# A change to a kernel

A Trainium2 kernel in raw Bass. Each change is traced through the code before it is run; then its result is given, and at the end why.

## The inputs

From the reference program:

~~~python
D_MODEL = 1024
BATCH = 1
SEQ = 256
DEPTH = 2
N_BRANCH = 4
A_HEADS = 4
A_HEAD_DIM = 128
A_WIDTH = A_HEADS * A_HEAD_DIM
IDX_HEADS = 4
IDX_DIM = 64
TOPK_MAX = 256
CB_WIDTH = 512
CB_CONV = 31
CC_WIDTH = 512
CC_CONV = 3
SB_HEADS = 4
SB_HEAD_DIM = 128
SB_WIDTH = SB_HEADS * SB_HEAD_DIM
D_FF = 2816
FFN_CONV = 3
ROPE_THETA = 500000.0
ROT_FRACTION_DIV = 4
BLOCK_Q = 128
NORM_EPS = 1e-6
SPLIT_SIZES = (A_WIDTH, A_WIDTH, A_WIDTH, IDX_HEADS * IDX_DIM, IDX_DIM, IDX_HEADS,
               2 * CB_WIDTH, 3 * CC_WIDTH, 3 * SB_WIDTH, N_BRANCH * D_MODEL)
N_IN = sum(SPLIT_SIZES)
RMS_EPS = 1e-6
Q_BLOCK = 128
MLA_HEADS = 4
MLA_NOPE = 64
MLA_ROPE = 32
MLA_V = 64
MLA_Q_LORA = 256
MLA_KV_LORA = 128
MLA_WIDTH = MLA_HEADS * MLA_V
ROPE_THETA_2 = 10000.0
GDN_HEADS = 4
GDN_DK = 128
GDN_DV = 128
GDN_CONV = 4
GDN_CHUNK = 64
GDN_WIDTH = GDN_HEADS * GDN_DV
MOBA_HEADS = 4
MOBA_DH = 64
MOBA_BLOCK = 256
MOBA_TOPK = 3
MOBA_WIDTH = MOBA_HEADS * MOBA_DH
T5_BUCKETS = 32
def setup_inputs(seed=0):
    out = dict(first_inputs(seed))
    for name, value in second_inputs(seed + 1).items():
        if name != "x":
            out[name + "_2"] = value
    return out
def setup_inputs(seed=0):
    import zlib
    import numpy as np
    out = dict(_drawn_inputs(seed))
    spreads = {}
    factors = {'g_qa': 6.894,
     'g_ka': 6.419,
     'cb_ln_b': 5.441,
     'norm_w_2': 8.0,
     'mla_q_norm_2': 8.0,
     'mla_w_uq_2': 2.901,
     'mla_kv_norm_2': 8.0,
     'gdn_norm_w_2': 8.0,
     't5_table_2': 4.911,
     'final_norm_w_2': 2.782}
    for name, (base, spread) in spreads.items():
        noise = np.random.default_rng([zlib.crc32(name.encode()), seed]).standard_normal(out[name].shape)
        drawn = base * np.exp(spread * noise) if base else spread * noise
        out[name] = __import__('jax').numpy.asarray(drawn.astype(out[name].dtype))
    for name, factor in factors.items():
        out[name] = (out[name] * factor).astype(out[name].dtype)
    return out
~~~

## The kernel

This version passes the check below. Parts that the changes do not touch are left out, as marked.

~~~python
from contextlib import ExitStack
import numpy as np
import concourse.bass as bass
from concourse import mybir
F32 = mybir.dt.float32
F32R = mybir.dt.float32r
I32 = mybir.dt.int32
ALU = mybir.AluOpType
ACT = mybir.ActivationFunctionType
AX = mybir.AxisListType
P = 128
S = 256
# ... lines 13 to 59 left out
MIX_PLAN = {
# ... lines 61 to 63 left out
        "indexer": [28, 51, 67, 67, 67, 67, 67, 67, 80, 80, 80, 80, 80, 88, 104, 105, 105, 105, 105, 107],
# ... lines 65 to 97 left out
        self.sems, self.table, self.bank, self.left = sems, {}, {}, {}
# ... lines 99 to 102 left out
    def up(self, name):
        self.count[name] += 1
        return self.sems[name], 1
    def now(self, name):
        return self.sems[name], self.count[name]
    def put(self, name, *key):
        self.table[key] = self.now(name)
    def at(self, *key):
        return self.table.get(key, (None, 0)) if self.first else self.table[key]
# ... lines 112 to 117 left out
SEMS = ("hi.a", "lo.v", "first.p", "second.p", "init.v",
        "norm.a", "norm.v", "norm.g", "norm.p", "mix.a", "mix.v", "ffn.a", "ffn.v", "two.a", "two.v",
        "tables.v", "tables.a", "tables.p", "conv.p", "conv.a", "conv.v", "conv.g",
        "indexer.p", "indexer.a", "indexer.v", "indexer.g", "sparse.p", "sparse.a", "sparse.v", "sparse.g",
# ... lines 122 to 125 left out
def build(nc, a, out):
    ctx = ExitStack()
    with ctx:
# ... lines 129 to 162 left out
        def part1(o, n):
            assert o + n <= 18568
            return w1[:, o:o + n]
        def part2(o, n):
            return w2[:, o:o + n]
        def c4(ap):
            return ap.rearrange("p (c s) -> p c s", s=S)
        def flat(ap):
            return ap.rearrange("p c s -> p (c s)")
        def heads(ap, n=4):
            return ap.rearrange("p (h d) -> p h d", h=n)
        def two(ap):
            return ap.rearrange("p (c s) -> p c s", c=2)
        def blocks(ap):
            return ap.rearrange("p (t n) -> p t n", t=2)
        def cols(h):
# ... lines 179 to 185 stand in the diff
        sv = blocks(part1(7560, 1024))
        lk0 = c4(part1(8584, 1024))
        lk1 = part1(9608, 512).rearrange("p (h s) -> p h s", s=P)
        glup = part1(10120, 1144).rearrange("p (c s) -> p c s", c=4)
        cacc = c4(part1(11264, 1024))
        ccp = part1(12288, 1032).rearrange("p (c s) -> p c s", c=4)
        gbS, yc = c4(part1(13320, 1024)), c4(part1(14344, 1024))
        toepS = part1(13320, 512)[0:4]
        rt = blocks(part1(14344, 192))
        gains = part1(15368, 640)
        mer1 = c4(part1(16008, 2048))
        qk = [heads(A1, 8), heads(B1, 8)]
# ... lines 198 to 200 left out
        wk, rl = c4(part1(18056, 512)), lk0
        csc = c4(part1(10120, 1024))
# ... lines 203 to 217 left out
        qm = [heads(b[:, 0:384]) for b in (bufA, bufB)]
        km = [heads(b[:, 384:768]) for b in (bufA, bufB)]
# ... lines 220 to 234 left out
        half_rows = [slice(0, 64), slice(64, P)]
# ... lines 236 to 259 left out
        pk, nk, r3 = (th(cell(8)) for _ in range(3))
# ... lines 261 to 267 left out
        up, now, put, at = V.up, V.now, V.put, V.at
# ... lines 269 to 280 left out
        def bc(ap, shape, ax=1):
            return ap.unsqueeze(ax).to_broadcast(shape)
# ... lines 283 to 337 left out
        class Banks:
            def __init__(self):
                self.turn, self.held = {"m": 0, "s": 0}, [None] * 8
            def take(self, e, kind, *key):
                b = self.turn[kind] % 4 + (4 if kind == "s" else 0)
                self.turn[kind] += 1
                for left in V.left.get(self.held[b], {}).values():
                    e.wait_ge(*left)
                self.held[b], V.bank[key] = key, b
                return banks[b]
        def bank(*key):
            return banks[V.bank.get(key, 0)]
        def leave(name, *key):
            V.left.setdefault(key, {})[name] = now(name)
        def tensor(e):
            ps = Banks()
            def group(o, pairs, start=True, stop=True):
                for i, (l_, r_) in enumerate(pairs):
                    done = e.matmul(o, l_, r_, start=start and i == 0, stop=stop and i == len(pairs) - 1)
                return done
            def turn(o, i_):
                n = i_.shape[0]
                return e.transpose(o, i_, ident[0:n, 0:n])
# ... lines 361 to 430 left out
            def norm_p(name, l):
                e.wait_ge(DMA["id"], 16)
                for tb in range(2):
                    for g in range(2):
                        bk = ps.take(e, "s", "nT", name, l, tb, g)
                        for i in range(4):
                            c = 4 * (i // 2) + 2 * g + i % 2
                            if i % 2 == 0:
                                e.wait_ge(*at("xn", name, l, tb, c // 2))
                            done = turn(bk[:, cols(i)], xn[:, tb, cols(c)])
                        done.then_inc(*up("norm.p"))
# ... lines 442 to 454 stand in the diff
                    e.wait_ge(*at(tag, "probs", l, tb))
                    for kb in range(tb + 1):
                        bk = ps.take(e, "s", tag, "pt", l, tb, kb)
                        for h in range(4):
                            done = turn(bk[:, cols(h)], g[:, h, kb * P:kb * P + P])
                        done.then_inc(*up(name))
                        put(name, tag, "pt", l, tb, kb)
            def tables_p(l):
                yield 5
                bk = ps.take(e, "s", "tables", l)
                e.wait_ge(DMA["tab"], 32)
                group(bk[0:4, 0:512], [(tab[:, :], A1[0:32, 0:512])]).then_inc(*up("tables.p"))
                put("tables.p", "tables", l)
            def conv_p(l):
# ... lines 469 to 472 left out
                group(bk[:, 0:S], [(onesb[:, :], csc[:, 0])]).then_inc(*up("conv.p"))
# ... lines 474 to 477 left out
                for tb in range(2):
                    done = group(bk[:, tb:tb + 1], [(csc[:, 0, cols(tb)], onesb[:, 0:1])])
                done.then_inc(*up("conv.p"))
                put("conv.p", "cvar", l)
                yield 29
                bk = ps.take(e, "s", "crstd", l)
                e.wait_ge(*at("crs", l))
                for tb in range(2):
                    done = turn(bk[:, cols(tb)], st[:, 14 + tb:15 + tb].to_broadcast([P, P]))
                done.then_inc(*up("conv.p"))
                put("conv.p", "crstd", l)
            def indexer_p(l):
# ... lines 490 to 511 stand in the diff
                    if tb == 0:
                        e.wait_ge(*at("qrope", l, 0))
                    else:
                        e.wait_ge(*at("qrope", l, 1))
                    for h0 in (0, 4):
                        bk = ps.take(e, "s", "qT", l, tb, h0)
                        for h in range(4):
                            done = turn(bk[:, cols(h)], qk[tb][:, h0 + h, :])
                        done.then_inc(*up("sparse.p"))
                        put("sparse.p", "qT", l, tb, h0)
                for tb in range(2):
                    yield 12 + tb
                    e.wait_ge(*at("qT", "in", l))
# ... lines 525 to 529 left out
                for tb in range(2):
                    bk = ps.take(e, "s", "sparse", "out", l, tb)
                    e.wait_ge(*at("sparse", "ptT", l, tb))
                    for h in range(4):
                        done = group(bk[:, cols(h)], [(vA[:, kb, cols(h)], pt[tb][kb][:, h, :]) for kb in range(tb + 1)])
                    done.then_inc(*up("sparse.p"))
                    put("sparse.p", "sparse", "out", l, tb)
            def stick_p(l):
                yield 0
                for g in range(3):
# ... lines 540 to 543 left out
                    if g < 2:
                        for j in range(2):
                            done = group(bk[:, j * S:j * S + S], [(skT[:, 2 * g + j, 0:P], sqT[:, 2 * g + j, :])])
                    else:
                        for h in range(4):
                            done = group(bk[:, cols(h)], [(skT[:, h, P:S], sqT[:, h, P:S])])
# ... lines 550 to 552 left out
                for g in range(2):
                    bk = ps.take(e, "s", "sbet", l, g)
                    e.wait_ge(*at("skeep", "in", l))
                    for j in range(2):
                        h = 2 * g + j
                        group(bk[:, j * S:j * S + S], [(con("trirev"), lk0[:, h]), (skT[:, h, 0:P], sqT[:, h, :])],
                              stop=False)
                        done = group(bk[:, j * S + P:j * S + S], [(onesb[:, :], lk1[:, h])], start=False)
# ... lines 561 to 563 left out
                for h in range(4):
                    done = group(bk[:, cols(h)], [(con("trirev"), lk1[:, h]), (skT[:, h, P:S], sqT[:, h, P:S])])
# ... lines 566 to 568 left out
                for g in range(2):
                    bk = ps.take(e, "s", "sout", l, g)
                    e.wait_ge(*at("sbet", "in", l))
                    for j in range(2):
                        h = 2 * g + j
                        group(bk[:, j * S:j * S + S], [(sv[:, 0, cols(h)], lk0[:, h])], stop=False)
                        done = group(bk[:, j * S + P:j * S + S], [(sv[:, 1, cols(h)], lk1[:, h])], start=False)
# ... lines 576 to 578 left out
            def mix_p(l):
                norm_p("mix", l)
                j = mix0(l)
                side = Tasks(conv=conv_p(l), indexer=indexer_p(l), sparse=sparse_p(l), stick=stick_p(l),
# ... lines 583 to 647 left out
            def bias_p(l):
                for h in range(4):
# ... lines 650 to 653 left out
                    group(bk[:, 0:S], [(bufB[:, 0:128], bufA[:, h * S:(h + 1) * S])]).then_inc(*up("bias.p"))
                    put("bias.p", "bias", h)
            def decay_p(l):
# ... lines 657 to 659 left out
                for tb in range(2):
                    done = turn(bk[:, 8 * tb:8 * tb + 8], rows8[:, cols(tb)])
# ... lines 662 to 666 left out
                for tb in range(2):
                    group(bk[:, 4 * tb:4 * tb + 4], [(con("tri"), gv[:, tb])])
                group(bk[:, 8:12], [(onesb[:, :], gv[:, 0])]).then_inc(*up("decay.p"))
                put("decay.p", "gsum", l)
                yield 3
                for tb in range(2):
# ... lines 673 to 675 left out
                    for h in range(4):
                        done = turn(bk[:, cols(h)], gc[:, tb, h:h + 1].to_broadcast([P, P]))
                    done.then_inc(*up("decay.p"))
                    put("decay.p", "gcT", l, tb)
            def pair_out_p(l, tag, V_of):
                for tb in range(2):
                    bk = ps.take(e, "s", tag, "out", l, tb)
                    e.wait_ge(*at(tag, "ptT", l, tb))
                    for h in range(4):
                        o = bk[64 * (h % 2):64 * (h % 2) + 64, (h // 2) * P:(h // 2) * P + P]
                        done = group(o, [(V_of(h, kb), pt[tb][kb][:, h, :]) for kb in range(tb + 1)])
                    done.then_inc(*up("latent.p"))
                    put("latent.p", tag, "out", l, tb)
            def latent_p(l):
                yield 1
                bk = ps.take(e, "s", "cqT", l)
                for c in range(2):
                    for tb in range(2):
                        if c == 0:
                            e.wait_ge(*at("lnorm", l, tb))
                        done = turn(bk[:, c * S + tb * P:c * S + tb * P + P], m0[:, tb, cols(c)])
# ... lines 697 to 699 left out
                for tb in range(2):
                    done = turn(bk[:, cols(tb)], m0[:, tb, 256:384])
                done.then_inc(*up("latent.p"))
                put("latent.p", "ckT", l)
                for tb in range(2):
# ... lines 705 to 709 left out
                    group(bk[:, 0:384], [(cqT[:, k, cols(tb)], wuq[:, k]) for k in range(2)]).then_inc(*up("latent.p"))
                    put("latent.p", "uq", l, tb)
                    bk = ps.take(e, "s", "ukv", l, tb)
                    group(bk[:, :], [(ckT[:, cols(tb)], wukv[:, :])]).then_inc(*up("latent.p"))
                    put("latent.p", "ukv", l, tb)
                yield 4
                for tb in range(2):
                    e.wait_ge(*at("mrope", l, tb))
                    for i, src in enumerate((qm[tb], km[tb])):
                        bk = ps.take(e, "s", "qmT", l, tb, i)
                        for h in range(4):
                            done = turn(bk[0:96, cols(h)], src[:, h, :])
# ... lines 722 to 733 left out
                for tb in range(2):
# ... lines 735 to 737 left out
                    logits_p("latent.p", l, tb, "moba",
                             lambda h, t: cq[64 * (h % 2):64 * (h % 2) + 64, h // 2, cols(t)],
                             lambda h, a0, a1: ck[64 * (h % 2):64 * (h % 2) + 64, h // 2, a0:a1], rowtiles=True)
# ... lines 741 to 745 left out
            def squares_p(name, l, sq, tag):
                bk = ps.take(e, "s", tag, "sums", l)
                for h in range(4):
                    if h % 2 == 0:
                        e.wait_ge(*at(tag, "squares", l, h // 2))
                    for tb in range(2):
                        done = group(bk[:, tb * 4 + h:tb * 4 + h + 1], [(sq[:, h, cols(tb)], onesb[:, 0:1])])
                done.then_inc(*up(name))
                put(name, tag, "sums", l)
            def scores_p(name, l, tb, src, tag):
                bk = ps.take(e, "s", tag, "scores", l, tb)
                for h in range(4):
                    done = group(bk[:, cols(h)], [(kc[:, h, cols(tb)], src[:, h, cols(tb)])])
                done.then_inc(*up(name))
                put(name, tag, "scores", l, tb)
            def products(bk, left, right, rows=half_rows):
                for g in range(8):
                    for r in rows:
                        done = group(by64(bk)[r, g], [(left[r, g], right[r, g])])
                return done
            def others_p(l):
# ... lines 767 to 771 left out
                for tb in range(2):
# ... lines 773 to 775 left out
                    for h in range(4):
                        done = turn(bk[:, cols(h)], vc[:, h, cols(tb)])
# ... lines 778 to 782 left out
                for h in range(4):
                    done = turn(bk[:, cols(h)], egc[:, 1, h:h + 1].to_broadcast([P, P]))
                done.then_inc(*up("others.p"))
                put("others.p", "egT", l)
            def delta_p(l):
# ... lines 788 to 796 left out
                for g in range(8):
                    for r in half_rows:
                        done = group(by64(bk)[r, g], [(BT[r, g], ident[r, r])])
# ... lines 800 to 802 left out
                for tb in range(2):
                    bk = ps.take(e, "s", "kc", "turned", l, tb)
                    for h in range(4):
                        done = turn(bk[:, cols(h)], kc[:, h, cols(tb)])
# ... lines 807 to 828 left out
                for g in range(8):
                    done = group(by64(bk)[up_, g], [(LTx[lo, g], T_[lo, g])])
# ... lines 831 to 836 left out
                for g in range(8):
                    done = group(by64(bk)[lo, g], [(Mm[up_, g], by128(TTw)[up_, g, 64:P])])
# ... lines 839 to 844 left out
                for h in range(4):
                    done = group(bk[:, cols(h)], [(TT[0][:, cols(h)], vb[:, 0, cols(h)])])
# ... lines 847 to 850 left out
                for h in range(4):
                    done = group(bk[:, cols(h)], [(ktk1[:, cols(h)], TT[1][:, cols(h)])])
# ... lines 853 to 858 left out
                for h in range(4):
                    done = group(bk[:, cols(h)], [(ke0[:, cols(h)], Ut[:, 0, cols(h)])])
# ... lines 861 to 863 left out
                for h in range(4):
                    done = group(bk[:, cols(h)], [(Ut[:, 0, cols(h)], AT[:, 0, cols(h)])])
# ... lines 866 to 871 left out
                for h in range(4):
                    done = group(bk[:, cols(h)], [(TT[1][:, cols(h)], vb[:, 1, cols(h)]), (WT[:, h, cols(1)], Sst[h])])
# ... lines 874 to 878 left out
                for h in range(4):
                    done = group(bk[:, cols(h)], [(Sst[h], qg[:, h, cols(1)]), (Ut[:, 1, cols(h)], AT[:, 1, cols(h)])])
# ... lines 881 to 884 left out
                for tb in range(2):
                    e.wait_ge(*at("osq", l, tb))
                    for h in range(4):
                        done = group(bk[:, tb * 4 + h:tb * 4 + h + 1], [(sqo[:, h, cols(tb)], onesb[:, 0:1])])
                done.then_inc(*up("delta.p"))
                put("delta.p", "osum", l)
                for p_ in range(2):
# ... lines 892 to 894 left out
                    for j in range(2):
                        for tb in range(2):
                            done = turn(bk[:, j * S + tb * P:j * S + tb * P + P],
# ... lines 898 to 980 left out
        def scalar(e):
            cut = [0]
            def split_hi(j):
# ... lines 984 to 991 left out
                e.activation(part_of(whi, j), part_raw(j), ACT.Copy).then_inc(*up("hi.a"))
# ... lines 993 to 996 left out
            def square_a(name, l, x_in):
                for tb in range(2):
                    for nh in range(2):
                        c = slice(512 * nh, 512 * nh + 512)
# ... lines 1001 to 1005 left out
            def norm_a(name, l, gname, x_in, j0):
                square_a(name, l, x_in)
                e.wait_ge(DMA["p"], 16)
                for n, (tb, s) in enumerate(NORM_STEPS):
                    if n == 1:
                        e.wait_ge(*at("xrs", name, l, 1))
                        for q in (1, 3):
                            e.activation(xn[:, 1, q * S:q * S + S], x[:, 1, q * S:q * S + S], ACT.Copy,
# ... lines 1014 to 1020 left out
                    for j in range(2):
                        c = 2 * s + j
                        e.activation(hhi[:, c, cols(tb)], bk[:, cols(2 * (s // 2) + j)], ACT.Copy,
# ... lines 1024 to 1027 left out
            def probs_a(name, l, tb, tag, lg, s0):
                g = heads(lg[tb])[:, :, 0:P * (tb + 1)]
# ... lines 1030 to 1034 left out
            def probsT_a(name, l, tag, war):
                for tb in range(2):
# ... lines 1037 to 1040 left out
                    e.activation(pt[tb][0].rearrange("p h k -> p (h k)"), bk[:, :], ACT.Copy).then_inc(*up(name))
# ... lines 1042 to 1058 left out
            def conv_a(l):
# ... lines 1060 to 1068 left out
                put("conv.a", "csig", l)
                yield 31
                e.wait_ge(*at("csilu", l))
                pair_free("yb", l)
                e.activation(F[PAIR["yb"]][0], cacc, ACT.Copy).then_inc(*up("conv.a"))
                put("conv.a", "yb", "hi", l)
            def indexer_a(l):
                yield 0
                for tb in range(2):
                    e.wait_ge(*at("ibuf", l, tb))
                    e.activation(mk[:, tb, 0:64], ibuf[:, tb, 256:320], ACT.Square,
                                 accum_out=st[:, 16 + 2 * tb:17 + 2 * tb]).then_inc(*up("indexer.a"))
# ... lines 1081 to 1092 stand in the diff
                    yield 5 * tb
                    e.wait_ge(*at("qk", l))
                    e.activation(heads(xnf[:, 1024 * tb:1024 * tb + 1024], 8), qk[tb], ACT.Square).then_inc(*up("sparse.a"))
                    put("sparse.a", "qsq", l, tb)
                for tb in range(2):
                    yield 10 + tb
                    if tb == 0:
                        e.wait_ge(*at("qrope", l, 1))
                    for h0 in (0, 4):
                        bk = bank("qT", l, tb, h0)
                        e.wait_ge(*at("qT", l, tb, h0))
                        e.activation(qkT[:, h0:h0 + 4, cols(tb)], heads(bk[:, :]), ACT.Copy).then_inc(*up("sparse.a"))
                        leave("sparse.a", "qT", l, tb, h0)
                put("sparse.a", "qT", "in", l)
# ... lines 1107 to 1112 left out
                for tb in range(2):
# ... lines 1114 to 1116 left out
                    e.activation(F[PAIR["ya"]][0][:, :, cols(tb)], heads(bk[:, :]), ACT.Copy).then_inc(*up("sparse.a"))
                    put("sparse.a", "ya", "hi", l, tb)
            def stick_a(l):
# ... lines 1120 to 1142 left out
                for g in range(2):
# ... lines 1144 to 1146 left out
                    e.activation(F[PAIR["yd"]][0][:, 2 * g:2 * g + 2], two(bk[:, :]), ACT.Copy).then_inc(*up("stick.a"))
                    put("stick.a", "yd", "hi", l, g)
            def short_a(l):
# ... lines 1150 to 1152 left out
                e.activation(F[PAIR["yc"]][0], yc, ACT.Copy).then_inc(*up("short.a"))
                put("short.a", "yc", "hi", l)
            def mix_a(l):
                j = mix0(l)
                side = Tasks(conv=conv_a(l), indexer=indexer_a(l), sparse=sparse_a(l), stick=stick_a(l), short=short_a(l),
                             **({"tables": tables_a(l)} if l == 0 else {}))
                def copies(name, dst_of, scale=None):
                    for i in range(2):
# ... lines 1161 to 1165 left out
                        e.activation(dst, bk[:, 0:dst.shape[1]], ACT.Copy, **kw).then_inc(*up("mix.a"))
                        leave("mix.a", name, l, i)
                for name, _, _, _ in MIX_IN:
# ... lines 1169 to 1181 left out
                    elif name == "idx":
                        for tb in range(2):
# ... lines 1184 to 1186 left out
                            e.activation(ibuf[:, tb], bk[:, 0:324], ACT.Copy).then_inc(*up("mix.a"))
                            put("mix.a", "ibuf", l, tb)
                            leave("mix.a", name, l, tb)
                    elif name in ("aq", "ak"):
                        h0 = 0 if name == "aq" else 512
                        copies(name, lambda tb: (A1, B1)[tb][:, h0:h0 + 512])
# ... lines 1193 to 1211 left out
                for n_b, (key, bi, name, _) in enumerate(BRANCHES):
                    for hf in range(2):
# ... lines 1214 to 1232 left out
                        if n_b == 3 and hf == 1:
                            for q in range(2):
# ... lines 1235 to 1237 left out
                                e.activation(hhi[:, 2 * q:2 * q + 2], mer1[:, 2 * q:2 * q + 2], ACT.Copy).then_inc(*up("mix.a"))
# ... lines 1239 to 1244 left out
                for q in range(2, 4):
                    e.wait_ge(*at("merged", l, 3, q))
                    e.activation(hhi[:, 2 * q:2 * q + 2], mer1[:, 2 * q:2 * q + 2], ACT.Copy).then_inc(*up("mix.a"))
# ... lines 1248 to 1251 left out
            def ffn_a(l):
                j = ffn0(l)
                for i6 in range(6):
# ... lines 1255 to 1258 left out
                    for i in range(n // 2):
# ... lines 1260 to 1263 left out
                        e.activation(gpad[:, i, :, 2:258], two(bk[:, :]), ACT.Copy).then_inc(*up("ffn.a"))
# ... lines 1265 to 1272 left out
                    for i in range(n // 2):
# ... lines 1274 to 1276 left out
                        e.activation(F[i6 % 2][0][:, 2 * i:2 * i + 2], fy[:, 2 * i:2 * i + 2], ACT.Copy).then_inc(*up("ffn.a"))
# ... lines 1278 to 1312 left out
            def pair_out_a(l, tag, c0):
                for tb in range(2):
                    bk = bank(tag, "out", l, tb)
                    e.wait_ge(*at(tag, "out", l, tb))
                    e.activation(yT[:, c0:c0 + 2, cols(tb)], heads(bk[:, 0:2 * P], 2), ACT.Copy).then_inc(*up("latent.a"))
                    put("latent.a", tag, "out", "in", l, tb)
                    leave("latent.a", tag, "out", l, tb)
            def latent_a(l):
# ... lines 1321 to 1332 left out
                for c in range(2):
                    e.activation(cqT[:, c], bk[:, c * S:c * S + S], ACT.Copy,
# ... lines 1335 to 1337 left out
                e.activation(ckT, bank("ckT", l)[:, 0:S], ACT.Copy, scale=prm("kvn2", l)).then_inc(*up("latent.a"))
                leave("latent.a", "ckT", l)
                put("latent.a", "ckT", "in", l)
                for tb in range(2):
                    yield 2 + tb
                    kv = heads(bank("ukv", l, tb)[:, :])
                    e.wait_ge(*at("ukv", l, tb))
                    e.activation(km[tb][:, :, 0:64], kv[:, :, 0:64], ACT.Copy).then_inc(*up("latent.a"))
                    put("latent.a", "km", l, tb)
                    e.activation(heads(vm[tb]), kv[:, :, 64:128], ACT.Copy).then_inc(*up("latent.a"))
                    leave("latent.a", "ukv", l, tb)
                yield 4
                for tb in range(2):
                    for i, dst in enumerate((qmT, kmT)):
# ... lines 1352 to 1355 left out
                        e.activation(dst[0:96, :, cols(tb)], heads(bk[0:96, :]), ACT.Copy).then_inc(*up("latent.a"))
# ... lines 1357 to 1376 left out
            def delta_a(l):
                yield 1
                squares_a("delta.a", l, kc, ksq, "kc")
                for lv in range(1, 7):
                    yield 4 + 2 * lv
                    r = half_rows[1] if lv == 6 else slice(0, P)
# ... lines 1383 to 1387 left out
                    e.activation(Mm[r], by64(bank("M", l, lv))[r], ACT.Copy).then_inc(*up("delta.a"))
# ... lines 1389 to 1392 left out
                e.activation(WT[:, :, cols(1)], heads(bank("W", l)[:, :]), ACT.Copy).then_inc(*up("delta.a"))
                leave("delta.a", "W", l)
                put("delta.a", "WT", l)
                for tb in range(2):
# ... lines 1397 to 1399 left out
                    e.activation(sqo[:, :, cols(tb)], heads(bk[:, :]), ACT.Square).then_inc(*up("delta.a"))
                    put("delta.a", "osq", l, tb)
                    e.activation(o4[:, :, cols(tb)], heads(bk[:, :]), ACT.Copy).then_inc(*up("delta.a"))
                    leave("delta.a", "o", l, tb)
                put("delta.a", "o4", l)
            def outs_a(l):
                for step, c in enumerate(OUT_ORDER):
# ... lines 1407 to 1411 left out
                    else:
                        e.wait_ge(*at("mla" if c == 0 else "moba", "gated", l))
                        e.wait_ge(*at("mla", "lg", l, 1, 1))
                        dst = (W0 if c == 0 else W3)[0]
                    e.activation(dst, yT[:, 2 * c:2 * c + 2], ACT.Copy).then_inc(*up("outs.a"))
                    put("outs.a", "fin", "hi", l, c)
            def two_a(l):
# ... lines 1419 to 1432 left out
                for n, (name, _, _) in enumerate(TWO_IN):
# ... lines 1434 to 1438 left out
                    if name in ("kc", "qc", "vc"):
                        for i in range(2):
# ... lines 1441 to 1447 left out
                            e.activation(gdp[:, i, :, 3:259], two(bk[:, :]), ACT.Copy).then_inc(*up("two.a"))
                            n = ("kc", "qc", "vc").index(name)
                            for u in range(2):
                                c = 2 * i + u
                                wc = 4 * ((4, 0, 8)[n] + c) + 3
                                e.activation((kc, qc, vc)[n][:, c], bk[:, u * S:u * S + S], ACT.Copy,
# ... lines 1454 to 1456 left out
                    elif name == "ba":
                        e.wait_ge(*at(name, "done", l))
                        e.activation(rows8, bank(name, l)[0:8, 0:S], ACT.Copy).then_inc(*up("two.a"))
                        put("two.a", "rows8", l)
                        leave("two.a", name, l)
                    elif name == "m0":
                        for tb in range(2):
                            if tb == 0:
                                e.wait_ge(*at(name, "done", l))
                            e.activation(m0[:, tb], bank(name, l, tb)[:, 0:416], ACT.Copy).then_inc(*up("two.a"))
                            put("two.a", "m0", "in", l, tb)
                            leave("two.a", name, l, tb)
                    elif name == "cqk":
                        for i, dst in enumerate((cq, ck)):
                            if i == 0:
                                e.wait_ge(*at(name, "done", l))
                            e.activation(flat(dst), bank(name, l, i)[:, :], ACT.Copy,
# ... lines 1474 to 1476 left out
                    elif name == "cvg":
                        for tb in range(2):
                            if tb == 0:
                                e.wait_ge(*at(name, "done", l))
                            e.activation(cv[:, tb], bank("cv", l, tb)[:, 0:256], ACT.Copy).then_inc(*up("two.a"))
# ... lines 1482 to 1516 left out
            for nh in range(2):
                c = slice(512 * nh, 512 * nh + 512)
                e.wait_ge(*at("y", 0, nh))
                e.dma_start(out[0, 0:P, c], xn[:, 0, c]).then_inc(DMA["out"], 16)
        def vector(e):
# ... lines 1522 to 1553 left out
            def norm_v(name, l, gname, adds, j0):
                ends_v(name, l, adds)
                e.wait_ge(*at("xrs", name, l, 0))
                for q in (0, 2):
                    c = slice(q * S, q * S + 2 * S)
# ... lines 1559 to 1563 left out
                for q in (0, 2):
                    c = slice(q * S, q * S + S)
# ... lines 1566 to 1579 left out
            def rope_v(name, v, nh, hd, cos, sin, tmp):
                x1, x2 = v[:, :, 0:hd], v[:, :, hd:2 * hd]
                c, s_ = bc(cos, [P, nh, hd]), bc(sin, [P, nh, hd])
# ... lines 1583 to 1589 left out
            def logits_v(name, l, tb, tag, lg, scale, mask, s0, rowtiles=False):
                nk = P * (tb + 1)
                g = heads(lg[tb])[:, :, 0:nk]
                for hp in range(2):
                    bk = bank(tag, "lg", l, tb, hp)
                    hs = slice(hp, hp + 3, 2) if rowtiles else slice(2 * hp, 2 * hp + 2)
                    e.wait_ge(*at(tag, "lg", l, tb, hp))
                    e.scalar_tensor_tensor(out=g[:, hs], in0=heads(bk[:, 0:2 * nk], 2), scalar=scale, in1=mask(tb, hp),
                                           op0=ALU.mult, op1=ALU.add).then_inc(*up(name))
                    leave(name, tag, "lg", l, tb, hp)
# ... lines 1600 to 1605 left out
                e.tensor_tensor(g, g, bc(st[:, s0 + 8:s0 + 12], [P, 4, nk], 2), ALU.mult).then_inc(*up(name))
# ... lines 1607 to 1616 left out
            def tables_v(l):
                name = "tables.v"
                ang, kk, ki, r_ = rt[:, :, 0:24], rt[:, :, 24:48], rt[:, :, 48:72], rt[:, :, 72:96]
# ... lines 1620 to 1622 left out
                def turns(which):
# ... lines 1624 to 1627 left out
                    e.tensor_scalar(kk, ang, float(1 / (2 * np.pi)), 0.0 if which else 0.25, ALU.mult,
                                    ALU.add).then_inc(*up(name))
                    e.wait_ge(*now(name))
                    e.tensor_scalar(kk, kk, MAGIC, -MAGIC, ALU.add, ALU.add).then_inc(*up(name))
                    e.wait_ge(*now(name))
                    e.tensor_scalar(ki, kk, 1 / 4096.0, MAGIC, ALU.mult, ALU.add).then_inc(*up(name))
# ... lines 1634 to 1636 left out
                    e.tensor_tensor(kk, kk, ki, ALU.subtract).then_inc(*up(name))
# ... lines 1638 to 1645 left out
                for which in range(2):
                    yield 1 + 2 * which
                    src = ang
                    for c in TWO:
# ... lines 1650 to 1653 left out
                        e.scalar_tensor_tensor(out=r_, in0=kk, scalar=-c, in1=r_, op0=ALU.mult,
# ... lines 1655 to 1670 left out
            def conv_v(l):
# ... lines 1672 to 1695 left out
                e.scalar_tensor_tensor(out=cacc, in0=bc(bank("cmean", l)[:, 0:S], [P, 4, S]), scalar=-1.0 / 512, in1=cacc,
# ... lines 1697 to 1712 left out
                e.tensor_tensor(cacc, cacc, bc(bank("crstd", l)[:, 0:S], [P, 4, S]), ALU.mult).then_inc(*up(name))
# ... lines 1714 to 1731 left out
            def indexer_v(l):
                name = "indexer.v"
                yield 0
                for tb in range(2):
                    kx = ibuf[:, tb, 256:320]
                    s0 = 16 + 2 * tb
                    e.wait_ge(*at("isq", l, tb))
                    e.tensor_scalar(st[:, s0:s0 + 1], st[:, s0:s0 + 1], 1.0 / 64, 1e-6, ALU.mult,
                                    ALU.add).then_inc(*up(name))
                    put(name, "iss", l, tb)
                    e.wait_ge(*at("irs", l, tb))
                    if tb == 0:
                        e.wait_ge(DMA["gn"], 16)
                        e.wait_ge(*at("cs", 1))
                    e.scalar_tensor_tensor(out=kx, in0=kx, scalar=st[:, s0 + 1:s0 + 2], in1=row("g_ki", l), op0=ALU.mult,
                                           op1=ALU.mult).then_inc(*up(name))
                    e.wait_ge(*now(name))
                    rope_v(name, ibuf[:, tb, 0:320].rearrange("p (h d) -> p h d", h=5), 5, 8, cs[:, tb, 16:24],
                           cs[:, tb, 40:48], mk[:, tb, 0:160].rearrange("p (a h d) -> p a h d", a=4, h=5))
                    put(name, "irope", l, tb)
                for tb in range(2):
                    nk = P * (tb + 1)
                    yield 2 + 9 * tb
                    for hp in range(2):
# ... lines 1756 to 1762 stand in the diff
                    e.wait_ge(*now(name))
                    e.tensor_tensor(rl[:, 0, 0:nk], rl[:, 0, 0:nk], rl[:, 1, 0:nk], ALU.add).then_inc(*up(name))
                    e.wait_ge(*now(name))
                    e.tensor_tensor(rl[:, 0, 0:nk], rl[:, 0, 0:nk], rl[:, 2, 0:nk], ALU.add).then_inc(*up(name))
                    e.wait_ge(*now(name))
                    e.tensor_tensor(wk[:, tb, 0:nk], rl[:, 0, 0:nk], rl[:, 3, 0:nk], ALU.add).then_inc(*up(name))
                    e.wait_ge(*now(name))
                    e.tensor_tensor(wk[:, tb, nk - P:nk], wk[:, tb, nk - P:nk], con("causal"), ALU.add).then_inc(*up(name))
                    if tb:
                        put(name, "scored", l)
                    src, s0 = wk[:, tb, 0:nk], 32 + 8 * tb
# ... lines 1774 to 1780 left out
                    e.tensor_scalar(mk[:, tb, 0:nk], src, -2e38, NEG, ALU.is_gt, ALU.mult).then_inc(*up(name))
                    e.wait_ge(*now(name))
                    e.tensor_tensor(mk[:, tb, nk - P:nk], mk[:, tb, nk - P:nk], con("causal"), ALU.add).then_inc(*up(name))
                    put(name, "mask", l, tb)
            def sparse_v(l):
                name = "sparse.v"
                for tb in range(2):
# ... lines 1788 to 1792 left out
                    e.tensor_reduce(st[:, s0:s0 + 8], heads(sq, 8), AX.X, ALU.add).then_inc(*up(name))
# ... lines 1794 to 1799 left out
                    e.tensor_tensor(v, v, bc(st[:, s0 + 8:s0 + 16], [P, 8, P], 2), ALU.mult).then_inc(*up(name))
                    yield 4 + 5 * tb
                    e.wait_ge(*now(name))
                    e.tensor_tensor(v[:, 0:4], v[:, 0:4], bc(row("g_q", l), [P, 4, P]), ALU.mult).then_inc(*up(name))
                    e.tensor_tensor(v[:, 4:8], v[:, 4:8], bc(row("g_k", l), [P, 4, P]), ALU.mult).then_inc(*up(name))
# ... lines 1805 to 1808 left out
                for tb in range(2):
                    yield 12 + tb
                    logits_v(name, l, tb, "sparse", [A1, B1], float(P) ** -0.5,
                             lambda t, hp: bc(mk[:, t, 0:P * (t + 1)], [P, 2, P * (t + 1)]), 96 + 16 * tb)
# ... lines 1813 to 1815 left out
                for tb in range(2):
                    e.wait_ge(*at("ya", "hi", l, tb))
                    hi, lo = F[PAIR["ya"]]
                    e.tensor_tensor(lo[:, :, cols(tb)], heads(bank("sparse", "out", l, tb)[:, :]), hi[:, :, cols(tb)],
# ... lines 1820 to 1822 left out
            def stick_v(l):
                name = "stick.v"
                yield 0
                for g in range(3):
# ... lines 1827 to 1829 left out
                    m = bc(con("m0"), [P, 2, S]) if g < 2 else bc(con("m0", 0, P), [P, 4, P])
# ... lines 1831 to 1838 left out
                for g in range(3):
                    bk = bank("sbet", l, g)
                    if g < 2:
                        dst, m, n = lk0[:, 2 * g:2 * g + 2], bc(con("n0"), [P, 2, S]), 2
                    else:
                        dst, m, n = lk1, bc(con("n0", 0, P), [P, 4, P]), 4
                    if g == 0:
                        e.wait_ge(*at("sbet", l, 2))
                    e.scalar_tensor_tensor(out=dst, in0=heads(bk[:, :], n), scalar=0.0, in1=m, op0=ALU.min,
# ... lines 1848 to 1882 left out
            def mix_v(l):
                j = mix0(l)
                side = Tasks(conv=conv_v(l), indexer=indexer_v(l), sparse=sparse_v(l), stick=stick_v(l), short=short_v(l),
# ... lines 1886 to 1988 left out
                        e.tensor_tensor(y2, y2, two(bank("up", l, i6, i)[:, :]), ALU.mult).then_inc(*up("ffn.v"))
# ... lines 1990 to 2022 left out
            def decay_v(l):
# ... lines 2024 to 2030 left out
                e.tensor_tensor(t4a, bg[:, :, 4:8], bc(prm("dtb", l), [P, 2, 4]), ALU.add).then_inc(*up(name))
# ... lines 2032 to 2036 left out
                e.scalar_tensor_tensor(out=gv, in0=t4a, scalar=-1.0, in1=bc(ea, [P, 2, 4]), op0=ALU.mult,
# ... lines 2038 to 2048 left out
                for tb in range(2):
                    e.tensor_tensor(heads(LT[:, tb]), bc(gc[:, tb], [P, 4, P], 2), bc(con("ahead"), [P, 4, P]),
# ... lines 2051 to 2056 left out
            def latent_v(l):
# ... lines 2058 to 2073 left out
                for tb in range(2):
# ... lines 2075 to 2087 left out
                    e.tensor_copy(km[tb][:, :, 64:96], bc(m0[:, tb, 384:416], [P, 4, 32])).then_inc(*up(name))
                    put(name, "mrope", l, tb)
                def mask_mla(tb, hp):
                    return bc(con("causal") if tb == 0 else mask1, [P, 2, P * (tb + 1)])
                def mask_moba(tb, hp):
                    return bia[:, hp:hp + 3:2, 128:256] if tb == 0 else bia[:, hp:hp + 3:2, :]
                for i, tag in enumerate(("mla", "moba")):
                    for tb in range(2):
                        yield 5 + 4 * i + tb
                        logits_v(name, l, tb, tag, lgm, 1.0, (mask_mla, mask_moba)[i], 96 + 16 * tb, rowtiles=i == 1)
# ... lines 2098 to 2103 left out
            def others_v(l):
# ... lines 2105 to 2119 left out
                for tb in range(2):
                    yield 2 + tb
                    e.wait_ge(*at("vT", l, tb))
                    if tb == 0:
                        e.wait_ge(*at("krs", l))
                        e.tensor_tensor(nk, ss[:, 0], rs[:, 0], ALU.mult).then_inc(*up(name))
# ... lines 2126 to 2136 left out
            def delta_v(l):
# ... lines 2138 to 2162 left out
                e.tensor_tensor(BT, LTc, bc(con("lv", 0, 64), [P, 8, 64]), ALU.mult).then_inc(*up(name))
# ... lines 2164 to 2428 left out
    def put(name, m):
        o, w = CN[name]
        c[0:m.shape[0], o:o + w] = m
# ... lines 2432 to 2460 left out
    return c, oh, np.ascontiguousarray(np.eye(P, dtype=np.float32)[::-1])
def pack_params(a):
    cols = []
# ... lines 2464 to 2505 left out
~~~

## The check

Each version is built for the chip and then run in the instruction-level simulator with its race detector on. The run must end, and the outputs must be finite and agree with the reference within bounds. A version can fail by a data race, a semaphore race, a deadlock, NaN or inf, wrong values, a read of memory that it has not written, or a refusal by the build. The simulator fills memory that was never written with NaN and refuses most reads of bytes that still belong to an earlier tile.

## Change 1, to the kernel above

~~~diff
--- before.py
+++ after.py
@@ -179,7 +179,7 @@
             return slice(h * P, h * P + P)
         A1, B1, vAf = part1(0, 1024), part1(1024, 1024), part1(2048, 1024)
         ibuf = blocks(part1(3072, 648))
-        iT = part1(3720, 1280)[0:64].rearrange("p (h s) -> p h s", h=5)
+        iT = part1(3720, 768).rearrange("p (h s) -> p h s", h=3)
         mk = c4(part1(5000, 512))
         sqT, skT = c4(part1(5512, 1024)), c4(part1(6536, 1024))
         gpad = part1(5512, 1032).rearrange("p (r c s) -> p r c s", r=2, c=2)
@@ -442,13 +442,14 @@
                         put("norm.p", "nT", name, l, tb, g)
             def logits_p(name, l, tb, tag, qT, kT, rowtiles=False):
                 nk = P * (tb + 1)
-                for hp in range(2):
-                    bk = ps.take(e, "s", tag, "lg", l, tb, hp)
-                    for j in range(2):
-                        h = hp + 2 * j if rowtiles else 2 * hp + j
-                        done = group(bk[:, j * nk:(j + 1) * nk], [(qT(h, tb), kT(h, 0, nk))])
-                    done.then_inc(*up(name))
-                    put(name, tag, "lg", l, tb, hp)
+                bks = [ps.take(e, "s", tag, "lg", l, tb, hp) for hp in range(2)]
+                for n in range(4):
+                    hp, j = (n % 2, n // 2) if rowtiles else (n // 2, n % 2)
+                    h = hp + 2 * j if rowtiles else 2 * hp + j
+                    done = group(bks[hp][:, j * nk:(j + 1) * nk], [(qT(h, tb), kT(h, 0, nk))])
+                    if j == 1:
+                        done.then_inc(*up(name))
+                        put(name, tag, "lg", l, tb, hp)
             def probs_p(name, l, tag, lg):
                 for tb in range(2):
                     g = heads(lg[tb])
@@ -490,22 +491,24 @@
                 yield 1
                 for tb in range(2):
                     e.wait_ge(*at("irope", l, tb))
-                    for h0, n in ((0, 4), (4, 1)):
-                        bk = ps.take(e, "s", "iT", l, tb, h0)
-                        for h in range(h0, h0 + n):
-                            done = turn(bk[0:64, cols(h - h0)], ibuf[:, tb, h * 64:h * 64 + 64])
-                        done.then_inc(*up("indexer.p"))
-                        put("indexer.p", "iT", l, tb, h0)
+                    bk = ps.take(e, "s", "iT", l, tb)
+                    for q in range(2):
+                        turn(bk[:, cols(q)], ibuf[:, tb, q * P:q * P + P])
+                    done = turn(bk[:, cols(2)], bc(ibuf[:, tb, 256:320], [P, 2, 64]))
+                    done.then_inc(*up("indexer.p"))
+                    put("indexer.p", "iT", l, tb)
                 for tb, step in ((0, 2), (1, 11)):
                     yield step
                     nk = P * (tb + 1)
                     e.wait_ge(*at("iT", "in", l))
-                    for hp in range(2):
-                        bk = ps.take(e, "s", "isc", l, tb, hp)
-                        for j in range(2):
-                            done = group(bk[:, j * nk:(j + 1) * nk], [(iT[:, 2 * hp + j, cols(tb)], iT[:, 4, 0:nk])])
-                        done.then_inc(*up("indexer.p"))
-                        put("indexer.p", "isc", l, tb, hp)
+                    bks = [ps.take(e, "s", "isc", l, tb, hp) for hp in range(2)]
+                    for j in range(2):
+                        for hp in range(2):
+                            r = slice(64 * hp, 64 * hp + 64)
+                            done = group(bks[hp][:, j * nk:(j + 1) * nk], [(iT[r, j, cols(tb)], iT[r, 2, 0:nk])])
+                            if j == 1:
+                                done.then_inc(*up("indexer.p"))
+                                put("indexer.p", "isc", l, tb, hp)
             def sparse_p(l):
                 for tb in range(2):
                     yield 10 + tb
@@ -1081,12 +1084,10 @@
                     put("indexer.a", "isq", l, tb)
                 yield 1
                 for tb in range(2):
-                    for h0, n in ((0, 4), (4, 1)):
-                        bk = bank("iT", l, tb, h0)
-                        e.wait_ge(*at("iT", l, tb, h0))
-                        e.activation(iT[:, h0:h0 + n, cols(tb)], heads(bk[0:64, 0:n * P], n),
-                                     ACT.Copy).then_inc(*up("indexer.a"))
-                        leave("indexer.a", "iT", l, tb, h0)
+                    e.wait_ge(*at("iT", l, tb))
+                    e.activation(iT[:, :, cols(tb)], heads(bank("iT", l, tb)[:, 0:384], 3),
+                                 ACT.Copy).then_inc(*up("indexer.a"))
+                    leave("indexer.a", "iT", l, tb)
                 put("indexer.a", "iT", "in", l)
             def sparse_a(l):
                 for tb in range(2):
@@ -1756,7 +1757,7 @@
                         bk = bank("isc", l, tb, hp)
                         e.wait_ge(*at("isc", l, tb, hp))
                         for j in range(2):
-                            h = 2 * hp + j
+                            h = hp + 2 * j
                             e.tensor_scalar(rl[:, h, 0:nk], bk[:, j * nk:(j + 1) * nk], 0.0, ibuf[:, tb, 320 + h:321 + h],
                                             ALU.max, ALU.mult).then_inc(*up(name))
                         leave(name, "isc", l, tb, hp)
~~~

### Trace

1. Hunks in order.
 - (a) `iT` goes from `part1(3720, 1280)[0:64]`, five groups of 256, to `part1(3720, 768)` on 128 partitions, three groups of 256.
 - (b) `logits_p` takes both "s" banks first, then issues four matmuls in an order set by `rowtiles`.
 - (c) `indexer_p`: one bank per tb for the transposes, key `("iT", l, tb)`, three 128-column transposes. The `isc` matmuls now use partition halves and two banks taken together.
 - (d) `indexer_a`: one copy of [128, 3, 128] per tb instead of two.
 - (e) `indexer_v`: the head is `hp + 2 * j`.

2. Hunk (a), space. The new range is columns 3720 to 4488 and the old one 3720 to 5000, so nothing grows along the row, and `mk` at 5000 stays clear. The new bytes are partitions 64 to 127 of columns 3720 to 4488. Does another view own them? Among the printed views, `ibuf` ends at 3072+648 = 3720 and the next starts at 5000. Lines 198-200 and 203-217 are left out, so later aliases are not all visible. An alias over all 128 partitions had to be ordered against the old lower half by the same instructions; only an upper-half-only alias would be new, and none is printed.

3. Hunk (c), transposes. For q=0 the input is `ibuf[:, tb, 0:128]`, heads 0 and 1. The output is [128,128] with head 0 on partitions 0-63 and head 1 on 64-127. For q=1 columns 128 to 256 give heads 2 and 3 in bank columns 128-255. The third input is `bc(ibuf[:, tb, 256:320], [P, 2, 64])`: [P,64] becomes [P,1,64], then [P,2,64] with a zero step. Element order is kx[0..63] twice, so the result has the key on partitions 0-63 and again on 64-127.

4. Is this third operand legal? `turn` uses `n = i_.shape[0]` = 128, so the identity is the full 128 by 128. The free count is 2*64 = 128, matching the 128 output partitions. Dim 0 is still the one partition step, which the Trainium skill's SBUF page requires, and the later dims are element steps. `conv_p` already transposes a zero-step operand, `st[...].to_broadcast([P, P])`, but in two dims. Whether the builder's transpose compares shape rank is not visible; the Trainium skill does not say it refuses a third dim, and an operand there is a 4-D pattern. A small refusal risk stays open.

5. Are the inputs ready? `e.wait_ge(*at("irope", l, tb))` precedes the three transposes. `irope` is put after the rope over `ibuf[:, tb, 0:320]`, which includes the normalized key. All 320 columns were written by the `idx` copy of 324. Closed.

6. Semaphore for the transposes. The increment rides on the third transpose. TensorE matmuls complete in program order, and all three use the full array, so one increment covers them. `put("indexer.p", "iT", l, tb)` follows; ACT waits `at("iT", l, tb)`. Increments fall from four to two per layer, and every value comes from `now`, so counts follow. The key `("iT", "in", l)` has a string second and cannot collide with `("iT", l, tb)`.

7. Hunk (d). Source is bank columns 0:384 as [128,3,128], all written by the three transposes. The destination `iT[:, :, cols(tb)]` is [128,3,128]. tb=0 fills columns 0-127 of each group, tb=1 fills 128-255. `put("indexer.a", "iT", "in", l)` comes after both, and PE waits on it before any `isc`. No unwritten bytes are read: `iT[r, 2, 0:nk]` with nk=256 was fully filled. `leave("indexer.a", "iT", l, tb)` matches the take key exactly.

8. Hunk (c), scores. For tb=0, nk=128: (j0,hp0) uses rows 0:64, group 0, head 0, into bank X columns 0:128. (j0,hp1) uses rows 64:128, head 1, bank Y 0:128. (j1,hp0) is head 2, X 128:256. (j1,hp1) is head 3, Y 128:256. For tb=1, nk=256, column ranges 0:256 and 256:512 exactly fill a 2 KiB bank. Both operands of each product share `r`, so start partitions 0 and 64 agree.

9. Could two row tiles meet in one bank? The Trainium skill's PSUM page says different row tiles writing one bank × quadrant at once collide. Bank X gets only rows 0:64 and bank Y only rows 64:128, and two consecutive turns modulo 4 are distinct banks. Neighbouring full-array work takes another bank, or the same only after `take` waits for the reader. Closed.

10. Start flags. Each product is one complete matmul with start and stop. The j=1 start clears bits over the bank but leaves the j=0 data, as the PSUM page states, and nothing accumulates afterwards. Closed.

11. Increments. hp0 increments at its j=1 product after its own j=0 product on the same row tile; hp1 likewise. DVE may read X while (j1,hp1) writes Y: different banks. No false early wait.

12. Hunk (e). `bk[:, j*nk:(j+1)*nk]` of bank hp holds head 2j+hp, and DVE uses h = hp+2j for both `rl[:, h]` and weight column 320+h. For hp=1, j=0 that is head 1, matching step 8. All four `rl` slots are written before the sums: 0,2 then 1,3.

13. Hunk (b). With rowtiles False, n=0..3 gives (0,0),(0,1),(1,0),(1,1), the old order. With True it gives (0,0),(1,0),(0,1),(1,1), heads 0,1,2,3. `cq[64*(h%2)...]` puts heads 0,2 on rows 0-63 in bank hp0 and heads 1,3 on rows 64-127 in hp1. `logits_v` reads heads hp and hp+2 through `slice(hp, hp + 3, 2)`. Each hp increments once, after its j=1.

14. Could taking both banks first deadlock? The hp1 wait now comes before the hp0 products. A new cycle needs the old tenant of hp1's bank to be released only after something between DVE's hp0 and hp1 reads. In `logits_v` those reads are adjacent with no yield, and the `isc` loop over hp likewise. The old code waited for the same release before hp1. Nothing waits on hp0's read alone except bank reuse later on PE. Closed.

15. Rotation. Two takes per layer disappear. With earlier takes A B C D, the first two `iT` takes still wait on A and B. The next two takes now wait on C and D, which the removed `iT` takes already waited on before them. Later takes wait on the same or older tenants. No stricter wait arises, and consumers look banks up through `V.bank`. A left-out line naming the old key `("iT", l, tb, h0)` would break, but none is printed.

16. Weighing. Layout, head mapping, banks, counts and waits agree. The riskiest new access is the three-dim zero-step transpose input, whose element count and order close through `bc(ibuf[:, tb, 256:320], [P, 2, 64])`; next are the row-tiled scores, closed by `bks[hp]` giving each row tile its own bank. The forecast is a pass, with a builder refusal of the transpose operand as the leftover risk.

Verdict before the run: it passes the check (chance of passing: 85 in 100).

### Result

The version was refused by the build.

~~~text
AssertionError: matmul: the stationary operand (lhsT) lowers to [[18568, 128], [0, 2], [1, 64]], which must be a [K, M] pattern with exactly one free dimension (got 3 dims including the partition dim); slice or rearrange lhsT so its free dims merge (the compiler back end: "RHS AP can only have one free dimension")
  line 590, in behind: side.run(MIX_AT.get(2 * (j - mix0(l)) + 1, ()))
  line 93, in run: due = next(g, None)
  line 497, in indexer_p: done = turn(bk[:, cols(2)], bc(ibuf[:, tb, 256:320], [P, 2, 64]))
  line 360, in turn: return e.transpose(o, i_, ident[0:n, 0:n])
~~~

## Trying a fix

The message comes from `done = turn(bk[:, cols(2)], bc(ibuf[:, tb, 256:320], [P, 2, 64]))`, a line that the change added. Its input is the stationary operand, lowered to `[[18568, 128], [0, 2], [1, 64]]`: 128 partitions, then two free dimensions. A step of 0 over 2 copies cannot merge with a step of 1 over 64 elements, and the build allows one free dimension. Step 4 left this risk open. `conv_p` passes a plain broadcast to 128 columns, one free dimension. The repair must still put the key on both partition halves of the bank. Two transposes of the plain `ibuf[:, tb, 256:320]`, one per entry of `half_rows`, do that without a second key in SBUF. The other printed `turn` inputs lower to one free dimension or are untouched.

~~~diff
--- before.py
+++ after.py
@@ -495,5 +495,6 @@
                     for q in range(2):
                         turn(bk[:, cols(q)], ibuf[:, tb, q * P:q * P + P])
-                    done = turn(bk[:, cols(2)], bc(ibuf[:, tb, 256:320], [P, 2, 64]))
+                    for r in half_rows:
+                        done = turn(bk[r, cols(2)], ibuf[:, tb, 256:320])
                     done.then_inc(*up("indexer.p"))
                     put("indexer.p", "iT", l, tb)
~~~

Each input is now [128, 64] with one free dimension, and each output is 64 partitions by 128 columns. Together they fill `cols(2)`, so the copy of 384 columns reads only written data. The increment stays on the last transpose, so counts hold. `pair_out_p` already writes matmuls at partition 64; a transpose there is the new risk, beside a left-out alias of the upper half of `iT`. A pass is likely. Chance of passing: 85 in 100.

The patched version was refused by the build.

~~~text
DOES NOT COMPILE: (Matmult: I-587)Source Kernel "kernel:"File "kernel.py",line 360 [INTERNAL_ERROR] [NCC_IBIR151] PSUM partition on transpose matrix multiplication outputs must be 0, got partition 64 instead!
[cut]
~~~

### A second try, on top of the first

The first try's cause was right: the refusal over the stationary operand's free dimensions is gone. Its patch fell short, since it placed this transpose where it may not write. The new message says that the output of a transpose matmul must start at PSUM partition 0 and got 64. Line 360 is `e.transpose` in `turn`. The second entry of `half_rows` is `slice(64, P)`, so `turn(bk[r, cols(2)], ...)` starts its output at partition 64. The key must still reach both halves. A plain matmul may write there, as `pair_out_p` does, and `delta_p` already multiplies a stationary operand by `ident` through `group`. With `ibuf[:, tb, 256:320]` stationary and `ident` moving, the product is the same 64 by 128 transposed key. No other printed `turn` output starts above partition 0.

~~~diff
--- before.py
+++ after.py
@@ -496,5 +496,5 @@
                         turn(bk[:, cols(q)], ibuf[:, tb, q * P:q * P + P])
                     for r in half_rows:
-                        done = turn(bk[r, cols(2)], ibuf[:, tb, 256:320])
+                        done = group(bk[r, cols(2)], [(ibuf[:, tb, 256:320], ident[:, :])])
                     done.then_inc(*up("indexer.p"))
                     put("indexer.p", "iT", l, tb)
~~~

Both products contract over 128 partitions, have one free dimension on each side and write separate halves of `cols(2)`. Each sets start and stop, and nothing accumulates, so clearing bits leaves the earlier data. The last one still carries the increment. What remains is the exactness of a plain product with the identity, and a left-out alias of the upper half of `iT`. Both weigh little, so a pass is likely. Chance of passing: 86 in 100.

The patched version passed the check.

The run confirms that the build takes both products, the second at partition 64, and that outputs agree with the reference within bounds; the patched version was not run on a chip. It does not show that `ident` products move the key bit for bit. The patch cures the fault and keeps the wide copy and the row-tiled scores, but gives up one transpose of the doubled key for two plain products. The low half could have stayed a `turn`.

## Why change 1 failed

The deciding rule comes from the build's message: the stationary operand of a matmul, which is what a transpose's data becomes, has exactly one free dimension. Two free dimensions, each with a count above 1, merge only if the outer step equals the inner step times the inner count; here that would be 64, and the outer step is 0. The first try met a second rule, from the back end: here, with float32 data, a transpose's PSUM output starts at partition 0. Before the change each head and the key were transposed separately, from a plain slice into `bk[0:64, ...]`, which kept both rules.

On a chip. The build refuses this version, so no program exists and nothing reaches a chip.

The trace in hindsight. Step 4 visited the right operand and underrated it. It judged by element count, 2*64 = 128, and by the SBUF page's rule on dim 0, and let "an operand there is a 4-D pattern" stand for the stationary operand too. It noted that `st[...].to_broadcast([P, P])` has only two dims, yet did not draw the difference: the free dimensions here have steps 0 and 1 and cannot merge.

The other printed transposes pass a slice or a broadcast with one free dimension, such as `qk[tb][:, h0 + h, :]` and `ibuf[:, tb, q * P:q * P + P]`. Writing out the new operand's steps and counts would have set it apart. Step 16 ranked it as the riskiest access but said that count and order closed it, which they do not.

Steps 8, 9 and 12, on the row tiles, the banks and the head mapping, hold, and the patched version keeps those lines. The first try named a transpose at partition 64 as its new risk and left open whether a transpose may write where a plain matmul may. `pair_out_p` writes at partition 64 with `group`, not with `turn`, so it was no precedent for a transpose.

To carry over. When a change gives a matmul or transpose a broadcast or multi-dimensional stationary operand, write out its steps and counts and check that the free dimensions merge into one, since this builder's matmul check demands exactly one. A matching element count does not show that. When a transpose's output moves, check its start partition as well: the back end demands 0 for this kernel's float32 transposes, while its plain float32 matmuls may start at 64.
